# A change to a kernel

A Trainium2 kernel in Tile. Each change is traced through the code before it is run; then its result is given, and at the end why.

## The inputs

From the reference program:

~~~python
D_MODEL = 2048
BATCH = 1
SEQ = 256
DEPTH = 2
N_MIXERS = 4
N_HEADS = 16
HEAD_DIM = D_MODEL // N_HEADS
ROPE_THETA = 500000.0
ROPE_FRACTION = 4
Q_BLOCK = 128
RMS_EPS = 1e-6
FFN_HIDDEN = ((8 * D_MODEL + 3 * 256 - 1) // (3 * 256)) * 256
MLA_Q_LORA = D_MODEL // 4
MLA_KV_LORA = D_MODEL // 4
MLA_NOPE = HEAD_DIM
MLA_ROPE = HEAD_DIM // 2
MLA_V = HEAD_DIM
IDX_HEADS = 16
IDX_DIM = 64
IDX_TOPK = 256
DIFF_HEADS = N_HEADS
DIFF_DIM = HEAD_DIM // 2
POS_OFFSET_MAX = 1024
kernel_name = 'hybrid_mla_dsa_diff_fox_trunk'
~~~

The reference program's inputs, by name, type and shape:

~~~text
x: float32 [1, 256, 2048]
c: float32 [1, 2048]
positions: int32 [1, 256]
ln_mix_g: float32 [2, 2048]
ln_ffn_g: float32 [2, 2048]
ada_w: float32 [2, 2048, 12288]
ada_b: float32 [2, 12288]
ffn_w_gate_up: float32 [2, 2048, 11264]
ffn_w_down: float32 [2, 5632, 2048]
mla_w_in: float32 [1, 2048, 1088]
mla_q_a_g: float32 [1, 512]
mla_kv_a_g: float32 [1, 512]
mla_w_q_b: float32 [1, 512, 3072]
mla_w_kv_b: float32 [1, 512, 4096]
mla_q_g: float32 [1, 192]
mla_k_g: float32 [1, 192]
mla_w_out: float32 [1, 2048, 2048]
dsa_w_in: float32 [1, 2048, 7248]
dsa_q_g: float32 [1, 128]
dsa_k_g: float32 [1, 128]
dsa_idx_k_g: float32 [1, 64]
dsa_w_out: float32 [1, 2048, 2048]
diff_w_in: float32 [0, 2048, 6144]
diff_q_g: float32 [0, 64]
diff_k_g: float32 [0, 64]
diff_lambda_q1: float32 [0, 64]
diff_lambda_k1: float32 [0, 64]
diff_lambda_q2: float32 [0, 64]
diff_lambda_k2: float32 [0, 64]
diff_subln_g: float32 [0, 128]
diff_w_out: float32 [0, 2048, 2048]
fox_w_in: float32 [0, 2048, 8208]
fox_b_f: float32 [0, 16]
fox_q_g: float32 [0, 128]
fox_k_g: float32 [0, 128]
fox_w_out: float32 [0, 2048, 2048]
~~~

## The kernel

This version passes the check below. Parts that the changes do not touch are left out, as marked.

~~~python
# ... lines 1 to 5 stand in the diff
from concourse._compat import with_exitstack
from concourse.masks import make_identity
F32 = mybir.dt.float32
F32R = mybir.dt.float32r
I32 = mybir.dt.int32
AF = mybir.ActivationFunctionType
ALU = mybir.AluOpType
AX = mybir.AxisListType
P = 128
T = 256
D = 2048
NK = D // P
HID = 5632
NH = 16
EPS = 1e-6
THETA = 500000.0
# ... lines 22 to 28 stand in the diff
HFA = 1
NHP = HP
LATED = 2
LATE = 2
CHUNKS = ((0, 4), (4, 4), (8, 4), (12, 4))
SHARE = {(k, j): (1, 3, 5) for k in (0, 4, 8, 12) for j in (0, 1)}
STEPS = 4
# ... lines 36 to 41 stand in the diff
    x_in, c_in, pos_in, ln_mix, ln_ffn, ada_w, ada_b, w_gu, w_dn,
    m_in, m_qag, m_kvag, m_qb, m_kvb, m_qg, m_kg, m_out,
    d_in, d_qg, d_kg, d_ikg, d_out, out,
):
# ... lines 46 to 58 stand in the diff
        return f"{s}_{uid[0]}"
    def misc():
# ... lines 61 to 73 stand in the diff
    S.activation(condT, pc[:, 0:16], AF.Silu)
    vrows = const.tile([P, P], F32, name="vrows")
    G.memset(vrows, 0.0)
    vT = const.tile([P, P], F32, name="vT")
    lnT = {("mix", 0): 0, ("mix", 1): 16, ("ffn", 0): 32, ("ffn", 1): 48}
    qagT, kvagT = vT[:, 64:68], vT[:, 68:72]
    gq_m = const.tile([P, 1], F32, name="gq_m")
    gq_d = const.tile([P, 1], F32, name="gq_d")
    def load_vectors():
        r0 = 0
        for ap, n in ((ln_mix.rearrange("l (k p) -> (l k) p", p=P), 32),
                      (ln_ffn.rearrange("l (k p) -> (l k) p", p=P), 32),
# ... lines 86 to 92 stand in the diff
        V.tensor_copy(vT, pv[:, 0:P])
        V.tensor_tensor(gq_m, vT[:, 72:73], vT[:, 73:74], op=ALU.mult)
        V.tensor_tensor(gq_d, vT[:, 74:75], vT[:, 75:76], op=ALU.mult)
        V.memset(gq_d[0:32, :], 1.0)
    cmask = const.tile([P, 384], F32, name="cmask")
    G.memset(cmask, 0.0)
    G.affine_select(cmask[:, 0:128], cmask[:, 0:128], pattern=[[-1, 128]],
                    compare_op=ALU.is_ge, fill=NEG, base=0, channel_multiplier=1)
    G.affine_select(cmask[:, 128:384], cmask[:, 128:384], pattern=[[-1, 256]],
                    compare_op=ALU.is_ge, fill=NEG, base=128, channel_multiplier=1)
    xs = [const.tile([P, D], F32, name=f"x{tt}") for tt in range(2)]
    ssq = const.tile([P, 2, 4], F32, name="ssq")
    ada_src = ["oT"]
    def raw_tile():
        return wp.tile([P, 1024], F32, tag="raw", name=nm("raw"), bufs=5)
    def ada_raw():
# ... lines 109 to 151 stand in the diff
                if t in pe:
                    PE.matmul(row[0:1, 0:w], condT[:, k:k + 1], raw[:, kk, :],
# ... lines 154 to 160 stand in the diff
        finish(acc)
    def ada_cols(layer, sec, which, kind, c0, pe=(), w=512):
        key = (layer, which, kind)
        if key not in aT:
            aT[key] = const.tile([P, NK], F32, name=nm("modT"))
        dst = aT[key]
        def finish(acc):
            n = w // P
            k0 = c0 // P
            if TRF(layer, which, k0):
                tot = st.tile([P, 8], F32, tag="tot", name=nm("tot"))[:, 0:n]
                for j0 in range(0, n, 4):
                    ps = misc()
                    for j in range(4):
                        PE.transpose(ps[:, j * P:(j + 1) * P], acc[:, (j0 + j) * P:(j0 + j + 1) * P], ident)
                    V.tensor_reduce(tot[:, j0:j0 + 4], ps.rearrange("p (j c) -> p j c", j=4), op=ALU.add, axis=AX.X)
            else:
                tot = misc()[:, 0:n]
                for j in range(n):
                    PE.matmul(tot[:, j:j + 1], acc[:, j * P:(j + 1) * P], ones[:, 0:1], start=True, stop=True)
            if kind == "a":
                l0 = lnT[(which, layer)] + k0
                V.scalar_tensor_tensor(dst[:, k0:k0 + n], tot, 1.0, vT[:, l0:l0 + n], op0=ALU.add, op1=ALU.mult)
            else:
                V.tensor_copy(dst[:, k0:k0 + n], tot)
        return ada_tiles(layer, sec * D + c0, w, finish, pe)
    def ada_gate(layer, sec, q, split=True):
        def finish(acc):
            t = sb.tile([P, 512], F32, tag="gB", name=nm("gB"), bufs=4)
            ps = misc()
            if split:
                w = wp.tile([P, 1024], F32R, tag="whi", name=nm("gsplit"))
                S.activation(w[:, 0:512], acc, AF.Copy)
                V.tensor_tensor(w[:, 512:1024], acc, w[:, 0:512].bitcast(F32), op=ALU.subtract)
                PE.matmul(ps, ones_r, w[:, 0:512], start=True, stop=False)
                PE.matmul(ps, ones_r, w[:, 512:1024], start=False, stop=True)
            else:
                PE.matmul(ps, ones, acc, start=True, stop=True)
            S.activation(t, ps, AF.Copy)
            gB[(layer, sec, q)] = t
        return ada_tiles(layer, sec * D + q * 512, 512, finish)
    class Stream:
        def __init__(self):
            self.jobs, self.rate, self.credit = [], 0.0, 0.0
        def start(self, jobs, rate):
            self.jobs, self.rate, self.credit = list(jobs), rate, 0.0
        def step(self):
            while self.jobs:
                try:
                    next(self.jobs[0])
                    return True
                except StopIteration:
                    self.jobs.pop(0)
            return False
        def tick(self):
            self.credit += self.rate
            while self.credit >= 1.0:
                self.credit -= 1.0
                self.step()
        def drain(self):
            while self.step():
                pass
    ada = Stream()
    def gate_jobs(layer, sec):
        return [ada_gate(layer, sec, q, (layer, sec) in SPLITG) for q in range(4)]
    def col_jobs(layer, sec, which, kind):
        return [ada_cols(layer, sec, which, kind, g * 512) for g in range(4)]
    def rstd(v, n, scale, out_ap):
        h = st.tile([P, 16], F32, tag="rs_h", name=nm("rs_h"))[:, 0:n]
        t = st.tile([P, 16], I32, tag="rs_t", name=nm("rs_t"))[:, 0:n]
        g = st.tile([P, 16], F32, tag="rs_g", name=nm("rs_g"))[:, 0:n]
        p = st.tile([P, 16], F32, tag="rs_p", name=nm("rs_p"))[:, 0:n]
        V.tensor_scalar(h, v, scale * 0.5, EPS * 0.5, op0=ALU.mult, op1=ALU.add)
        V.tensor_scalar(t, h.bitcast(I32), 1, None, op0=ALU.logical_shift_right)
        V.tensor_scalar(t, t, -1.0, float(0x5EF759DF - 2 ** 31), op0=ALU.mult, op1=ALU.add)
        y = t.bitcast(F32)
        V.tensor_tensor(g, y, y, op=ALU.mult)
        V.tensor_tensor(g, g, h, op=ALU.mult)
        V.scalar_tensor_tensor(y, g, -1.50088, y, op0=ALU.add, op1=ALU.mult)
        V.tensor_tensor(g, y, y, op=ALU.mult)
        V.tensor_tensor(g, g, h, op=ALU.mult)
# ... lines 242 to 248 stand in the diff
    def mm3(ps, xh, xl, wh, wl, start, stop):
        PE.matmul(ps, xh, wh, start=start, stop=False)
        PE.matmul(ps, xh, wl, start=False, stop=False)
        PE.matmul(ps, xl, wh, start=False, stop=stop)
    def act_get(tiles, k):
        return tiles[k // 4][0][:, k % 4, :], tiles[k // 4][1][:, k % 4, :]
    def project(acts, src, r0, c0, w=512, nk=NK, late=0):
        banks = [accbank(), accbank()]
        rest = []
        def products(k, ws, tt):
            for kk in range(2):
                ah, al = act_get(acts, k + kk)
                s = slice(tt * P, (tt + 1) * P)
                mm3(banks[tt][:, 0:w], ah[:, s], al[:, s], ws[0][:, kk, :], ws[1][:, kk, :],
                    k + kk == 0, k + kk == nk - 1)
        for k in range(0, nk, 2):
            ws = wload(src[r0 + k * P:r0 + (k + 2) * P, c0:c0 + w], 2, w)
            ada.tick()
            if k >= nk - 2 * late:
                products(k, ws, 0)
                rest.append((k, ws))
                continue
            for kk in range(2):
                ah, al = act_get(acts, k + kk)
                for tt in range(2):
                    s = slice(tt * P, (tt + 1) * P)
                    mm3(banks[tt][:, 0:w], ah[:, s], al[:, s], ws[0][:, kk, :], ws[1][:, kk, :],
                        k + kk == 0, k + kk == nk - 1)
        for k, ws in rest:
            products(k, ws, 1)
        return banks
# ... lines 280 to 293 stand in the diff
        xn = []
        for tt in range(2):
            t = sb.tile([P, 512], F32, tag="xn", name=nm("xn"), bufs=4)
            xv = xs[tt][:, g * 512 + j0 * P:g * 512 + j1 * P]
            if xn_act:
                S.activation(t[:, j0 * P:j1 * P], xv, AF.Copy, scale=r[:, tt:tt + 1])
            else:
                V.tensor_scalar(t[:, j0 * P:j1 * P], xv, r[:, tt:tt + 1], None, op0=ALU.mult)
            xn.append(t)
        for j in range(j0, j1, 2):
            ps = misc()
            for jj in range(2):
                for tt in range(2):
                    PE.transpose(ps[:, jj * T + tt * P:jj * T + (tt + 1) * P],
                                 xn[tt][:, (j + jj) * P:(j + jj + 1) * P], ident)
            for jj in range(2):
                k = g * 4 + j + jj
                pp = ps[:, jj * T:(jj + 1) * T]
                S.activation(hi[:, j + jj, :], pp, AF.Identity, scale=at[:, k:k + 1], bias=bt[:, k:k + 1])
                hf = sb.tile([P, T], F32, tag="hf", name=nm("hf"))
                if k % hf_act or hf_act == 1:
                    S.activation(hf, pp, AF.Identity, scale=at[:, k:k + 1], bias=bt[:, k:k + 1])
                else:
                    V.tensor_scalar(hf, pp, at[:, k:k + 1], bt[:, k:k + 1], op0=ALU.mult, op1=ALU.add)
                V.tensor_tensor(lo[:, j + jj, :], hf, hi[:, j + jj, :].bitcast(F32), op=ALU.subtract)
        return hi, lo
    def residual(ps, tt, nb, layer, sec, stats, final=False):
        y = sb.tile([P, 512], F32, tag="xn", name=nm("y"), bufs=4)
        g = gB[(layer, sec, nb)]
        xb = xs[tt][:, nb * 512:(nb + 1) * 512]
# ... lines 324 to 330 stand in the diff
            sumsq(xb, 512, ssq[:, tt, nb:nb + 1])
    gbc = const.tile([P, 256], F32, name="gbc")
    cs = const.tile([P, 2, 2, 32], F32, name="cs")
# ... lines 334 to 351 stand in the diff
        ang = sb.tile([P, 2, 32], F32, tag="hf", name="ang")
        for tt in range(2):
            V.tensor_scalar(ang[:, tt, :], invf, pos_f[:, tt:tt + 1], None, op0=ALU.mult)
        TWO_PI = 2.0 * math.pi
# ... lines 356 to 359 left out
        for i, shift in enumerate((math.pi / 2, 0.0)):
            u = sb.tile([P, 2, 32], F32, tag="ropet", name=nm("rr_u"))
            n = sb.tile([P, 2, 32], F32, tag="ropet", name=nm("rr_n"))
            V.tensor_scalar(n, ang, 1.0 / TWO_PI, shift / TWO_PI, op0=ALU.mult, op1=ALU.add)
            V.tensor_scalar(n, n, MAGIC, None, op0=ALU.add)
            V.tensor_scalar(n, n, -MAGIC, None, op0=ALU.add)
            V.scalar_tensor_tensor(u, n, -c1, ang, op0=ALU.mult, op1=ALU.add)
            V.scalar_tensor_tensor(u, n, -c2, u, op0=ALU.mult, op1=ALU.add)
            V.scalar_tensor_tensor(u, n, -c3, u, op0=ALU.mult, op1=ALU.add)
            if shift:
                V.tensor_scalar(u, u, shift, None, op0=ALU.add)
            V.tensor_scalar(u, u, -3.1415925, 3.1415925, op0=ALU.max, op1=ALU.min)
            S.activation(cs[:, i], u, AF.Sin)
    def rope_table(name, half, gcol):
        a = const.tile([P, 2, 2 * half], F32, name=name + "A")
        b = const.tile([P, 2, 2 * half], F32, name=name + "B")
        step = 32 // half
        for tt in range(2):
            cc, ss = cos[:, tt, ::step], sin[:, tt, ::step]
            if gcol is None:
# ... lines 380 to 390 left out
    def rope(src, dst, tab, tt, half, nh):
        a, b = tab
        w = 2 * half
        t = sb.tile([P, 128], F32, tag="ropet", name=nm("ropet"))
        t = t[:, 0:nh * w].rearrange("p (h d) -> p h d", h=nh)
        ab = a[:, tt:tt + 1, :].to_broadcast([P, nh, w])
        b1 = b[:, tt:tt + 1, 0:half].to_broadcast([P, nh, half])
        b2 = b[:, tt:tt + 1, half:w].to_broadcast([P, nh, half])
        V.tensor_tensor(t[:, :, 0:half], src[:, :, half:w], b1, op=ALU.mult)
        V.tensor_tensor(t[:, :, half:w], src[:, :, 0:half], b2, op=ALU.mult)
        V.tensor_tensor(dst[:, :, 0:w], src[:, :, 0:w], ab, op=ALU.mult)
        V.tensor_tensor(dst[:, :, 0:w], dst[:, :, 0:w], t, op=ALU.add)
    def rope2(src, dst, tab, half, nh):
        a, b = tab
        w = 2 * half
        t = sb.tile([P, 2, nh, w], F32, tag="ropet2", name=nm("ropet2"), bufs=1)
        ab = a.unsqueeze(2).to_broadcast([P, 2, nh, w])
        bb = b.unsqueeze(2).to_broadcast([P, 2, nh, w])
        V.tensor_tensor(t[:, :, :, 0:half], src[:, :, :, half:w], bb[:, :, :, 0:half], op=ALU.mult)
        V.tensor_tensor(t[:, :, :, half:w], src[:, :, :, 0:half], bb[:, :, :, half:w], op=ALU.mult)
# ... lines 411 to 428 left out
        V.tensor_tensor(mx, mx, nsc, op=ALU.mult)
# ... lines 430 to 448 left out
        V.tensor_tensor(o_lo, po, o_hi.bitcast(F32), op=ALU.subtract)
    def out_proj(oT, src, layer):
        for nb in range(4):
            banks = project(oT, src, 0, nb * 512, late=LATE if nb == 3 else 0)
            for tt in range(2):
                residual(banks[tt], tt, nb, layer, 2, True)
    def ffn(layer, acts, final, first=None):
        gu, dn = w_gu[layer], w_dn[layer]
        for part, groups in enumerate(((0, 1, 2, 3), (4, 5, 6, 7), (8, 9, 10))):
            gT = []
            for j in groups:
                bg, bu = first if first and j == 0 else (project(acts, gu, 0, j * 512), None)
                sg = []
                for tt in range(2):
                    t = sb.tile([P, 512], F32, tag="xn", name=nm("sg"), bufs=4)
                    S.activation(t, bg[tt], AF.Silu)
                    sg.append(t)
                if bu is None:
                    bu = project(acts, gu, 0, HID + j * 512)
                hi, lo = pair_tiles("oT")
                for tt in range(2):
                    V.tensor_tensor(sg[tt], bu[tt], sg[tt], op=ALU.mult)
                    ps = misc()
                    for i in range(4):
                        PE.transpose(ps[:, i * P:(i + 1) * P], sg[tt][:, i * P:(i + 1) * P], ident)
                    pv = ps.rearrange("p (c t) -> p c t", c=4)
                    s = slice(tt * P, (tt + 1) * P)
                    S.activation(hi[:, :, s], pv, AF.Copy)
                    V.tensor_tensor(lo[:, :, s], pv, hi[:, :, s].bitcast(F32), op=ALU.subtract)
                gT.append((hi, lo))
            if part == 0:
                yield
            last = part == 2
            for nb in range(4):
                banks = project(gT, dn, groups[0] * 512, nb * 512, nk=4 * len(groups),
                                late=LATED if last and nb == 3 else 0)
                for tt in range(2):
                    residual(banks[tt], tt, nb, layer, 5, last, final=last and final)
# ... lines 487 to 489 left out
    def w_in_tile(kp, c0):
        return wload(m_in[kp * 2 * P:(kp + 1) * 2 * P, c0:c0 + 512], 2, 512)
# ... lines 492 to 503 left out
            mm3(tailb[:, 0:T], w[0][:, kk, :], w[1][:, kk, :], act[0][:, k % 4, :], act[1][:, k % 4, :],
                k == 0, k == NK - 1)
    def chunk_ada(k0, n):
        for ji, (sec, kind) in enumerate(((1, "a"), (0, "b"))):
# ... lines 508 to 514 stand in the diff
    for i, _ in enumerate(work[0]):
        if i == VEC_AT:
            load_vectors()
        if i == X_AT:
            load_x()
        if i == ROT_AT:
            build_rotary()
    r = norm_stats()
    for ci, (k0, n) in enumerate(CHUNKS):
# ... lines 524 to 526 left out
        nxt = work[ci + 1] if ci + 1 < len(work) else iter(())
        tiles = [(kp, banks, c0) for kp in range(k0 // 2, (k0 + n) // 2) for banks, c0 in ((cqb, 0), (ckb, 512))]
        if k0 + n == NK:
            tiles.sort(key=lambda t: t[2])
        for kp, banks, c0 in tiles:
            w = w_in_tile(kp, c0)
            for _ in range(STEPS):
# ... lines 534 to 536 left out
        for _ in nxt:
            pass
    def ffn0_cols(g, w=512):
        return [ada_cols(0, 4, "ffn", "a", g * 512, (), w),
                ada_cols(0, 3, "ffn", "b", g * 512, (), w)]
    ada.start(gate_jobs(0, 2) + ffn0_cols(0, 1024) + ffn0_cols(2), 1.0)
    ada_src[0] = "hT"
    ones_r = const.tile([P, P], F32R, name="ones_r")
# ... lines 545 to 551 stand in the diff
            for tt in range(2):
                sumsq(banks[tt], 512, v[:, tt:tt + 1])
            rstd(v, 2, 1.0 / 512, r)
            hi, lo = pair_tiles("hT")
            cn = []
            for tt in range(2):
                t = sb.tile([P, 512], F32, tag="xn", name=nm("xn"), bufs=4)
                S.activation(t, banks[tt], AF.Copy, scale=r[:, tt:tt + 1])
                cn.append(t)
            for j in range(0, 4, 2):
                ps = misc()
                for jj in range(2):
                    for tt in range(2):
                        PE.transpose(ps[:, jj * T + tt * P:jj * T + (tt + 1) * P],
                                     cn[tt][:, (j + jj) * P:(j + jj + 1) * P], ident)
                for jj in range(2):
                    pp, g = ps[:, jj * T:(jj + 1) * T], gT[:, j + jj:j + jj + 1]
                    S.activation(hi[:, j + jj, :], pp, AF.Copy, scale=g)
# ... lines 570 to 574 left out
        tail_sb = sb.tile([P, T], F32, tag="hf", name="tail_m")
        S.activation(tail_sb, tailb[:, 0:T], AF.Copy)
        pk = misc()
        for tt in range(2):
            PE.transpose(pk[:, tt * P:(tt + 1) * P], tail_sb[:, tt * P:(tt + 1) * P], ident)
        kpe = const.tile([P, 2, 64], F32, name="kpe")
        kpe_ss = const.tile([P, 2], F32, name="kpe_ss")
        for tt in range(2):
            src = pk[:, tt * P + 64:(tt + 1) * P]
            sumsq(src, 64, kpe_ss[:, tt:tt + 1])
            rope(src.rearrange("p (h d) -> p h d", h=1), kpe[:, tt:tt + 1, :], tabk, tt, 32, 1)
    msc = const.tile([P, 2, 1], F32, name="msc")
    dsc = const.tile([P, 2, 1], F32, name="dsc")
    for i, sgn in enumerate((1.0, -1.0)):
        G.memset(msc[:, i, :], sgn * 192 ** -0.5)
        G.memset(dsc[:, i, :], sgn * 128 ** -0.5)
    oT = []
    for hp in range(8):
        if hp % 2 == 0:
            oT.append(pair_tiles("oT"))
# ... lines 595 to 601 stand in the diff
            q_r = sb.tile([P, 2, 2, 64], F32, tag="q_r", name=nm("q_r"), bufs=1)
            k_r = sb.tile([P, 2, 2, 64], F32, tag="k_r", name=nm("k_r"), bufs=1)
            for tt in range(2):
                S.activation(q_s[:, tt], qb[tt][:, 0:384].rearrange("p (h d) -> p h d", h=2), AF.Copy)
            for tt in range(2):
                S.activation(kv[:, tt], kb[tt].rearrange("p (h d) -> p h d", h=2), AF.Copy)
# ... lines 608 to 614 left out
            V.tensor_tensor(kss, kss, kpe_ss.unsqueeze(2).to_broadcast([P, 2, 2]), op=ALU.add)
            r8 = st.tile([P, 2, 4], F32, tag="r8", name=nm("r8"))
            rstd(v8.rearrange("p a b -> p (a b)"), 8, 1.0 / 192, r8.rearrange("p a b -> p (a b)"))
            rk = r8[:, 1, :].rearrange("p (t h) -> p t h", t=2)
            for tt in range(2):
                for h in range(2):
                    S.activation(kv[:, tt, h, 0:128], kv[:, tt, h, 0:128], AF.Copy, scale=rk[:, tt, h:h + 1])
            V.tensor_tensor(k_r, kpe.unsqueeze(2).to_broadcast([P, 2, 2, 64]),
                            rk.unsqueeze(3).to_broadcast([P, 2, 2, 64]), op=ALU.mult)
            rope2(q_s, q_r, tabq, 32, 2)
            qs = st.tile([P, 2, 4], F32, tag="qs", name=nm("qs"))
            V.tensor_tensor(qs, r8[:, 0:1, :].to_broadcast([P, 2, 4]), msc.to_broadcast([P, 2, 4]), op=ALU.mult)
            qs = qs.rearrange("p s (h t) -> p s h t", h=2)
            pqn, pkn, prr = misc(), misc(), misc()
            for tt in range(2):
                for h in range(2):
                    c = h * T + tt * P
                    PE.transpose(pqn[:, c:c + P], q_s[:, tt, h, 64:192], ident)
                    PE.transpose(pkn[:, c:c + P], kv[:, tt, h, 0:128], ident)
                PE.transpose(prr[:, tt * P:(tt + 1) * P], q_r[:, tt].rearrange("p h d -> p (h d)"), ident)
                PE.transpose(prr[:, T + tt * P:T + (tt + 1) * P], k_r[:, tt].rearrange("p h d -> p (h d)"), ident)
            qrT = sb.tile([P, 4, T], F32, tag="qT4", name=nm("qrT"), bufs=1)
            knT = sb.tile([P, 3, T], F32, tag="kT4", name=nm("knT"), bufs=1)
            G.memset(qrT[64:128, 2, :], 0.0)
            G.memset(qrT[0:64, 3, :], 0.0)
            S.activation(qrT[:, 0:2, :], pqn.rearrange("p (h t) -> p h t", h=2), AF.Copy, scale=gq_m)
            S.activation(knT[:, 0:2, :], pkn.rearrange("p (h t) -> p h t", h=2), AF.Copy)
            for h in range(2):
                rows = slice(h * 64, h * 64 + 64)
                S.activation(qrT[rows, 2 + h, :], prr[rows, 0:T], AF.Copy)
            S.activation(knT[:, 2, :], prr[:, T:2 * T], AF.Copy)
            hh = (hp % 2) * 2
            attention([[(qrT[:, h, :], knT[:, h, :]), (qrT[:, 2 + h, :], knT[:, 2, :])] for h in range(2)],
                      [(kv[:, 0, h, 128:256], kv[:, 1, h, 128:256]) for h in range(2)], qs[:, 0], qs[:, 1], cmask,
                      oT[-1][0][:, hh:hh + 2, :], oT[-1][1][:, hh:hh + 2, :])
    ada.rate = 1.0
    out_proj(oT, m_out, 0)
# ... lines 652 to 658 stand in the diff
            first = ([accbank(), accbank()], [accbank(), accbank()])
        for g in range(4):
            if cols and g == 0:
                ada.start(cols, 1.5)
            if cols and g == 3:
                ada.drain()
            acts.append(norm_group(r, g, aT[(layer, "ffn", "a")], aT[(layer, "ffn", "b")], xn_act=bool(cols) and g in XNA, hf_act=HFA if cols else 2))
            if cols:
                for kp in range(2):
                    rows = slice((g * 4 + kp * 2) * P, (g * 4 + kp * 2 + 2) * P)
                    for banks, c0 in zip(first, (0, HID)):
                        wh, wl = wload(w_gu[layer][rows, c0:c0 + 512], 2, 512)
# ... lines 671 to 678 left out
        f = ffn(layer, acts, final, first)
# ... lines 680 to 682 left out
        for _ in f:
# ... lines 684 to 687 left out
    r = norm_stats()
# ... lines 689 to 703 left out
    tail_sb = sb.tile([P, T], F32, tag="hf", name="tail_d")
    S.activation(tail_sb, tailb[:, 0:T], AF.Copy)
    pk = misc()
    for tt in range(2):
        PE.transpose(pk[:, tt * P:(tt + 1) * P], tail_sb[:, tt * P:(tt + 1) * P], ident)
    iw = const.tile([P, 2, 16], F32, name="iw")
    ik = sb.tile([P, 2, 128], F32, tag="hf", name="ik")
    ikss = st.tile([P, 2], F32, tag="ikss", name="ikss", bufs=1)
    ikr = st.tile([P, 2], F32, tag="ikr", name="ikr", bufs=1)
    for tt in range(2):
# ... lines 714 to 716 left out
    for tt in range(2):
        t = sb.tile([P, 64], F32, tag="ikn", name=nm("ikn"))
# ... lines 719 to 723 left out
    for tt in range(2):
        PE.transpose(pk2[:, tt * P:(tt + 1) * P], ik[:, tt, :], ident)
    ikT = const.tile([P, T], F32, name="ikT")
    V.tensor_copy(ikT, pk2[:, 0:T])
    score = const.tile([P, 384], F32, name="score")
    V.tensor_copy(score, cmask)
    rng = (slice(0, 128), slice(128, 384))
    for ib in range(2):
        banks = project(acts, d_in, 0, 6144 + ib * 512)
        iqT = sb.tile([P, 4, T], F32, tag="qT4", name=nm("iqT"), bufs=1)
        iq = sb.tile([P, 2, 8, 64], F32, tag="q4", name=nm("iq"))
        for tt in range(2):
            S.activation(iq[:, tt], banks[tt].rearrange("p (h d) -> p h d", h=8), AF.Copy)
        rope2(iq, iq, tabi, 8, 8)
        for j in range(0, 4, 2):
            ps = misc()
            for jj in range(2):
                for tt in range(2):
                    PE.transpose(ps[:, jj * T + tt * P:jj * T + (tt + 1) * P],
                                 iq[:, tt].rearrange("p h d -> p (h d)")[:, (j + jj) * P:(j + jj + 1) * P], ident)
            V.tensor_copy(iqT[:, j:j + 2, :], ps.rearrange("p (c t) -> p c t", c=2))
        for h in range(8):
# ... lines 746 to 748 left out
            PE.matmul(ps[:, 0:128], q[:, 0:128], ikT[rows, 0:128], start=True, stop=True)
            PE.matmul(ps[:, 128:384], q[:, 128:256], ikT[rows, :], start=True, stop=True)
            rl = sb.tile([P, 384], F32, tag="pT", name=nm("rl"), bufs=3)
            S.activation(rl, ps[:, 0:384], AF.Relu, scale=0.125)
            for tt in range(2):
                V.scalar_tensor_tensor(score[:, rng[tt]], rl[:, rng[tt]], iw[:, tt, ib * 8 + h:ib * 8 + h + 1],
                                       score[:, rng[tt]], op0=ALU.mult, op1=ALU.add)
    smask = const.tile([P, 384], F32, name="smask")
    for tt in range(2):
        for it in range(TOPK // 8):
            m8 = st.tile([P, 8], F32, tag="m8", name=nm("m8"))
            V.max(m8, score[:, rng[tt]])
            V.match_replace(score[:, rng[tt]], m8, score[:, rng[tt]], -3e38)
    V.tensor_scalar(smask, score, -2e38, NEG, op0=ALU.is_gt, op1=ALU.mult)
    V.tensor_tensor(smask, smask, cmask, op=ALU.min)
    oT = []
    for g in range(4):
        oT.append(pair_tiles("oT"))
        q4 = sb.tile([P, 2, 4, 128], F32, tag="q4", name=nm("q4"))
        k4 = sb.tile([P, 2, 4, 128], F32, tag="k4", name=nm("k4"))
        v4t = sb.tile([P, 2, 4, 128], F32, tag="v4t", name=nm("v4t"), bufs=1)
        v16 = st.tile([P, 2, 8], F32, tag="v16", name=nm("v16"))
        r16 = st.tile([P, 2, 8], F32, tag="r16", name=nm("r16"))
        def evac(banks, dst):
# ... lines 773 to 779 stand in the diff
                    sumsq(k4[:, tt, h, :], 128, v16[:, 1, tt * 4 + h:tt * 4 + h + 1])
            rstd(v16[:, 1, :], 8, 1.0 / 128, r16[:, 1, :])
            rope2(k4, k4, tabk, 16, 4)
            for tt in range(2):
# ... lines 784 to 790 stand in the diff
                    sumsq(q4[:, tt, h, :], 128, v16[:, 0, h * 2 + tt:h * 2 + tt + 1])
            rope2(q4, q4, tabq, 16, 4)
            rstd(v16[:, 0, :], 8, 1.0 / 128, r16[:, 0, :])
            qs = st.tile([P, 2, 8], F32, tag="qs8", name=nm("qs8"))
            V.tensor_tensor(qs, r16[:, 0:1, :].to_broadcast([P, 2, 8]), dsc.to_broadcast([P, 2, 8]), op=ALU.mult)
        vb = project(acts, d_in, 0, 4096 + g * 512)
        evac(vb, v4t)
        qT = sb.tile([P, 4, T], F32, tag="qT4", name=nm("qT4"), bufs=1)
        kT = sb.tile([P, 4, T], F32, tag="kT4", name=nm("kT4"), bufs=1)
        for j in range(0, 4, 2):
            pq, pk = misc(), misc()
            for jj in range(2):
                for tt in range(2):
                    c = jj * T + tt * P
                    PE.transpose(pq[:, c:c + P], q4[:, tt, j + jj, :], ident)
                    PE.transpose(pk[:, c:c + P], k4[:, tt, j + jj, :], ident)
            S.activation(qT[:, j:j + 2, :], pq.rearrange("p (h t) -> p h t", h=2), AF.Copy, scale=gq_d)
# ... lines 808 to 812 left out
                      qs[:, 0, h0 * 2:h0 * 2 + 4].rearrange("p (h t) -> p h t", h=2),
                      qs[:, 1, h0 * 2:h0 * 2 + 4].rearrange("p (h t) -> p h t", h=2), smask,
                      oT[-1][0][:, h0:h0 + 2, :], oT[-1][1][:, h0:h0 + 2, :])
    out_proj(oT, d_out, 1)
# ... lines 817 to 822 stand in the diff
_OUTS = [((1, 256, 2048), 'float32')]
def kernel(**inputs):
    import numpy as _np
    import concourse.bacc as _bacc
    import concourse.tile as _tile
    from concourse import mybir as _mybir
    from concourse.bass_utils import run_bass_kernel_spmd as _run
    nc = _bacc.Bacc("TRN2", target_bir_lowering=False, num_devices=1)
    arrays, args = {}, []
    for name in _INS:
        a = _np.ascontiguousarray(inputs[name])
        arrays[f"in_{name}_dram"] = a
        args.append(nc.dram_tensor(f"in_{name}_dram", a.shape, _mybir.dt.from_np(a.dtype), kind="ExternalInput").ap())
    for i, (shape, dtype) in enumerate(_OUTS):
        dt = _mybir.dt.from_np(_np.dtype(dtype))
        args.append(nc.dram_tensor(f"out_{i}_dram", shape, dt, kind="ExternalOutput").ap())
    with _tile.TileContext(nc) as tc:
        trunk_kernel(tc, *args)
    r = _run(nc, [arrays], core_ids=[0])
    return r.results[0]["out_0_dram"]
~~~

## The check

Each version is built for the chip and then run in the instruction-level simulator with its race detector on. The run must end, and the outputs must be finite and agree with the reference within bounds. A version can fail by a data race, a semaphore race, a deadlock, NaN or inf, wrong values, a read of memory that it has not written, or a refusal by the build. The simulator fills memory that was never written with NaN and refuses most reads of bytes that still belong to an earlier tile. Tile gives a tile its slot at its first write; tiles of one tag take their slots in the order in which the code first writes them, while other ready work may be reordered; a deadlock over slots is found when the kernel is built. The race detector takes semaphore waits and drains, with what follows from them, as order. Queue order serves between TensorE's matmuls and transposes, except in the row-tile case below; on another engine it does not order a compute instruction's write after an earlier compute instruction's read, whatever the distance. It also counts as data races, when nothing orders them, two engines on one PSUM bank and 32-partition quadrant, reads included; two matmuls from different row tiles of one tiling mode into one bank and quadrant; and two Pool instructions in which different Q7 cores both read or both write the same 16 partitions, the cores being counted from each operand's start partition. A wait on an engine's compute instruction covers its earlier compute instructions. Most reads of SBUF or PSUM bytes last written under another tensor's name are refused, padding included.

## Change 1, to the kernel above

~~~diff
--- before.py
+++ after.py
@@ -1,5 +1,8 @@
+import heapq
 import math
 from contextlib import ExitStack
+import einops
+import numpy as np
 import concourse.bass as bass
 import concourse.tile as tile
 from concourse import mybir
@@ -22,7 +25,6 @@
 NEG = -1e30
 TOPK = 64
 HP = 400
-HELD = (3, 3)
 TRF = lambda l, w, k: l == 1 or w == "ffn"
 SPLITG = ((1, 2), (0, 5), (1, 5))
 XNA = (0, 1, 2, 3)
@@ -36,6 +38,254 @@
 X_AT = 8
 VEC_AT = 3
 ROT_AT = 8
+class VTile:
+    def __init__(self, pool, shape, dtype, tag, bufs, name):
+        self.pool, self.shape, self.dtype = pool, tuple(shape), dtype
+        self.tag, self.bufs, self.name = tag, bufs, name
+        self.free = 1
+        for n in self.shape[1:]:
+            self.free *= n
+        self.grain = 1 if self.free <= 256 else 16
+        self.writes, self.reads = [], []
+        self.ops = []
+        self.real = None
+    def get(self):
+        if self.real is None:
+            kw = {"tag": self.tag} if self.tag else {}
+            if self.bufs is not None:
+                kw["bufs"] = self.bufs
+            self.real = self.pool.real.tile(list(self.shape), self.dtype, name=self.name, **kw)
+        return self.real
+class VA:
+    def __init__(self, tile, ids, chain):
+        self.tile, self.ids, self.chain = tile, ids, chain
+        self._box = self._real = None
+    @property
+    def shape(self):
+        return self.ids.shape
+    def _to(self, ids, step):
+        return VA(self.tile, ids, self.chain + (step,))
+    def __getitem__(self, k):
+        return self._to(self.ids[k], lambda a: a[k])
+    def rearrange(self, pattern, **kw):
+        return self._to(einops.rearrange(self.ids, pattern, **kw), lambda a: a.rearrange(pattern, **kw))
+    def bitcast(self, dt):
+        return self._to(self.ids, lambda a: a.bitcast(dt))
+    def unsqueeze(self, i):
+        return self._to(np.expand_dims(self.ids, i), lambda a: a.unsqueeze(i))
+    def to_broadcast(self, shape):
+        return self._to(np.broadcast_to(self.ids, shape), lambda a: a.to_broadcast(shape))
+    def box(self):
+        if self._box is None:
+            f = self.tile.free
+            first, last = int(self.ids.flat[0]), int(self.ids[(-1,) * self.ids.ndim])
+            cells = np.unique((self.ids[0].ravel() % f) // self.tile.grain)
+            mask = 0
+            for c in cells.tolist():
+                mask |= 1 << c
+            self._box = (first // f, last // f, mask)
+        return self._box
+    def get(self):
+        if self._real is None:
+            a = self.tile.get()
+            for step in self.chain:
+                a = step(a)
+            self._real = a
+        return self._real
+def meets(a, b):
+    return a[0] <= b[1] and b[0] <= a[1] and bool(a[2] & b[2])
+class VPool:
+    def __init__(self, rec, real, bufs, psum=False):
+        self.rec, self.real, self.bufs, self.psum = rec, real, bufs, psum
+        self.lines = {}
+    def tile(self, shape, dtype, tag="", name="", bufs=None):
+        t = VTile(self, shape, dtype, tag, bufs, name)
+        self.lines.setdefault(tag or name, []).append(t)
+        return VA(t, np.arange(t.shape[0] * t.free).reshape(t.shape), ())
+class Op:
+    __slots__ = ("seq", "eng", "call", "args", "kw", "prio", "hold", "lat", "bytes", "reads", "writes", "deps", "order",
+                 "start", "end", "seen", "kind", "why", "binds")
+def elems(v):
+    n = 1
+    for k in v.shape[1:]:
+        n *= k
+    return n
+class Recorder:
+    def __init__(self):
+        self.ops, self.boosts = [], [0]
+    def add(self, eng, kind, call, args, kw, writes, reads, hold, lat, nbytes=0):
+        op = Op()
+        op.seq, op.eng, op.kind, op.call, op.args, op.kw = len(self.ops), eng, kind, call, args, kw
+        op.prio = op.seq - self.boosts[-1]
+        op.hold, op.lat, op.bytes = hold, lat, nbytes
+        op.writes, op.reads = writes, reads
+        op.deps, op.order = {}, {}
+        for v, w in [(v, False) for v in reads] + [(v, True) for v in writes]:
+            t, box = v.tile, v.box()
+            if w and eng == "PE":
+                box = (box[0], box[1], -1)
+            for o, b in t.writes:
+                if o is not op and meets(b, box):
+                    op.deps[o.seq] = o
+            if w:
+                for o, b in t.reads:
+                    if o is not op and meets(b, box):
+                        op.deps[o.seq] = o
+                covers = lambda b: box[0] <= b[0] and b[1] <= box[1] and b[2] & ~box[2] == 0
+                t.writes = [x for x in t.writes if not covers(x[1]) or x[1][2] == -1] + [(op, box)]
+                t.reads = [x for x in t.reads if not covers(x[1])]
+            else:
+                t.reads.append((op, box))
+            if not t.ops or t.ops[-1] is not op:
+                t.ops.append(op)
+        self.ops.append(op)
+        return op
+    def boost(self, offset):
+        rec = self
+        class Ctx:
+            def __enter__(self):
+                rec.boosts.append(offset)
+            def __exit__(self, *a):
+                rec.boosts.pop()
+        return Ctx()
+def is_psum(v):
+    return v.tile.pool.psum
+class Engine:
+    def __init__(self, rec, name, real):
+        self.rec, self.name, self.real = rec, name, real
+    def __getattr__(self, method):
+        def record(*args, **kw):
+            every = list(args) + list(kw.values())
+            views = [a for a in every if isinstance(a, VA)]
+            out = args[0]
+            writes = [v for v in (out, kw.get("accum_out")) if isinstance(v, VA)]
+            reads = [v for v in views if v is not out and v is not kw.get("accum_out")]
+            if method == "dma_start":
+                v = views[0]
+                nbytes = elems(v) * v.shape[0] * 4
+                hold, lat = (90, 0) if self.name == "SP" else (300, 0)
+                if not isinstance(out, VA):
+                    reads, writes = [views[0]], []
+                self.rec.add(self.name, "dma", getattr(self.real, method), args, kw, writes, reads, hold, lat, nbytes)
+                return
+            hold, lat = cost(self.name, method, args, kw, reads)
+            self.rec.add(self.name, method, getattr(self.real, method), args, kw, writes, reads, hold, lat)
+        return record
+def cost(eng, method, args, kw, reads):
+    n = elems(args[0])
+    scalars = sum(1 for v in reads[1:] if elems(v) == 1)
+    if eng == "PE":
+        if method == "transpose":
+            return 109, 240
+        if args[1].tile.dtype == F32R:
+            return 13.3 + n / 2.4, 260
+        return max(224.0, 4 * n / 2.4 + 10), 240
+    if eng == "DVE":
+        if method in ("max", "match_replace"):
+            return 75 + 1.04 * elems(args[2] if method == "match_replace" else args[1]), 150
+        if method == "tensor_reduce":
+            return 70 + 1.04 * elems(args[1]), 150
+        if method == "tensor_tensor_reduce":
+            return 75 + 1.04 * n, 240
+        if method in ("tensor_tensor", "scalar_tensor_tensor"):
+            return 70 + 62 * scalars + 1.04 * n, 150
+        if method in ("tensor_scalar", "tensor_copy"):
+            fast = not any(is_psum(v) for v in reads)
+            return 70 + 62 * scalars + (0.53 if fast else 1.04) * n, 150
+        return 90 + 1.04 * n, 150
+    if eng == "ACT":
+        src = args[1]
+        hold = (50 if is_psum(src) else 95) + 0.834 * n + 93 * scalars
+        if kw.get("accum_out") is not None:
+            hold += 92
+        return hold, 190
+    return 200 + 1.1 * n, 200
+DMA_RATE = 350.0
+DMA_FIRST, DMA_LAST = 900.0, 1300.0
+def link(rec, pools):
+    for pool in pools:
+        for line in pool.lines.values():
+            line = sorted((t for t in line if t.ops), key=lambda t: t.ops[0].seq)
+            held = []
+            for i, t in enumerate(line):
+                first = t.ops[0]
+                if i:
+                    o = line[i - 1].ops[0]
+                    if o is not first:
+                        first.order[o.seq] = o
+                if len(held) == (t.bufs if t.bufs is not None else pool.bufs):
+                    old = min(held, key=lambda x: x.ops[-1].seq)
+                    if old.ops[-1].seq >= first.seq:
+                        raise RuntimeError(f"no buffer for {t.name}")
+                    held.remove(old)
+                    for o in old.ops:
+                        first.deps[o.seq] = o
+                held.append(t)
+def place(rec):
+    ops = rec.ops
+    follow = [[] for _ in ops]
+    left = [0] * len(ops)
+    ready = [0.0] * len(ops)
+    for op in ops:
+        for o in op.deps.values():
+            follow[o.seq].append((op, True))
+        for o in op.order.values():
+            follow[o.seq].append((op, False))
+        left[op.seq] = len(op.deps) + len(op.order)
+        op.why = None
+    engines = ["PE", "DVE", "ACT", "POOL", "SP"]
+    free = dict.fromkeys(engines, 0.0)
+    later = {e: [] for e in engines}
+    now = {e: [] for e in engines}
+    for op in ops:
+        if not left[op.seq]:
+            heapq.heappush(later[op.eng], (0.0, op.prio, op.seq))
+    chan = 0.0
+    done = []
+    while len(done) < len(ops):
+        best = None
+        for e in engines:
+            if now[e]:
+                t = free[e]
+            elif later[e]:
+                t = max(free[e], later[e][0][0])
+            else:
+                continue
+            if best is None or t < best[0]:
+                best = (t, e)
+        if best is None:
+            raise RuntimeError("the order has a cycle")
+        t, e = best
+        while later[e] and later[e][0][0] <= t:
+            _, p, s = heapq.heappop(later[e])
+            heapq.heappush(now[e], (p, s))
+        op = ops[heapq.heappop(now[e])[1]]
+        op.start = t
+        free[e] = t + op.hold
+        op.end = t + op.hold
+        if op.kind == "dma":
+            chan = max(chan, t + DMA_FIRST) + op.bytes / DMA_RATE
+            op.seen = chan + DMA_LAST
+        else:
+            op.seen = op.end + op.lat
+        done.append(op)
+        for f, data in follow[op.seq]:
+            if not data:
+                at = op.start
+            elif f.eng == op.eng and op.kind != "dma":
+                at = op.end
+            else:
+                at = op.seen
+            if at > ready[f.seq]:
+                ready[f.seq], f.why = at, op
+            left[f.seq] -= 1
+            if not left[f.seq]:
+                heapq.heappush(later[f.eng], (ready[f.seq], f.prio, f.seq))
+    return done
+def issue(done):
+    real = lambda a: a.get() if isinstance(a, VA) else a
+    for op in done:
+        op.call(*[real(a) for a in op.args], **{k: real(v) for k, v in op.kw.items()})
 @with_exitstack
 def trunk_kernel(
     ctx: ExitStack, tc: tile.TileContext,
@@ -46,13 +296,18 @@
     nc = tc.nc
     x_in, out = x_in[0], out[0]
     m_in, m_qb, m_kvb, m_out, d_in, d_out = (a[0] for a in (m_in, m_qb, m_kvb, m_out, d_in, d_out))
-    const = ctx.enter_context(tc.tile_pool(name="const", bufs=1))
-    big = ctx.enter_context(tc.tile_pool(name="big", bufs=8))
-    wp = ctx.enter_context(tc.tile_pool(name="wp", bufs=3))
-    sb = ctx.enter_context(tc.tile_pool(name="sb", bufs=2))
-    st = ctx.enter_context(tc.tile_pool(name="st", bufs=4))
-    psa = ctx.enter_context(tc.tile_pool(name="psa", bufs=4, space=bass.MemoryType.PSUM))
-    psm = ctx.enter_context(tc.tile_pool(name="psm", bufs=4, space=bass.MemoryType.PSUM))
+    rec = Recorder()
+    pools = []
+    def pool(name, bufs, **kw):
+        pools.append(VPool(rec, ctx.enter_context(tc.tile_pool(name=name, bufs=bufs, **kw)), bufs, bool(kw)))
+        return pools[-1]
+    const = pool("const", 1)
+    big = pool("big", 8)
+    wp = pool("wp", 3)
+    sb = pool("sb", 2)
+    st = pool("st", 4)
+    psa = pool("psa", 4, space=bass.MemoryType.PSUM)
+    psm = pool("psm", 4, space=bass.MemoryType.PSUM)
     uid = [0]
     def nm(s):
         uid[0] += 1
@@ -61,13 +316,14 @@
         return psm.tile([P, 512], F32, tag="ms", name=nm("ms"))
     def accbank():
         return psa.tile([P, 512], F32, tag="acc", name=nm("acc"))
-    V, S, G, PE = nc.vector, nc.scalar, nc.gpsimd, nc.tensor
+    V, S, G, PE, Q = (Engine(rec, n, e) for n, e in (("DVE", nc.vector), ("ACT", nc.scalar), ("POOL", nc.gpsimd),
+                                                     ("PE", nc.tensor), ("SP", nc.sync)))
     ident = const.tile([P, P], F32, name="ident")
-    make_identity(nc, ident)
+    rec.add("POOL", "identity", lambda a: make_identity(nc, a), (ident,), {}, [ident], [], 2500, 200)
     ones = const.tile([P, P], F32, name="ones")
     G.memset(ones, 1.0)
     crow = sb.tile([16, P], F32, tag="ropet", name="crow")
-    nc.sync.dma_start(crow, c_in[0].rearrange("(k p) -> k p", p=P))
+    Q.dma_start(crow, c_in[0].rearrange("(k p) -> k p", p=P))
     pc = misc()
     PE.transpose(pc[:, 0:16], crow, ident[0:16, 0:16])
     condT = const.tile([P, NK], F32, name="condT")
@@ -86,7 +342,7 @@
                       (m_qag[0].rearrange("(k p) -> k p", p=P), 4),
                       (m_kvag[0].rearrange("(k p) -> k p", p=P), 4),
                       (m_qg[:, 64:192], 1), (m_kg[:, 64:192], 1), (d_qg, 1), (d_kg, 1)):
-            nc.scalar.dma_start(vrows[r0:r0 + n, :], ap)
+            S.dma_start(vrows[r0:r0 + n, :], ap)
             r0 += n
         pv = misc()
         PE.transpose(pv[:, 0:P], vrows, ident)
@@ -109,43 +365,31 @@
         if ada_src[0] == "raw":
             return raw_tile()
         return big.tile([P, 1024], F32, tag=ada_src[0], name=nm("araw"))
-    held = [0]
     def wload(src, r, w):
         n = r * w
         raw = raw_tile()
-        nc.sync.dma_start(raw[:, 0:n].rearrange("p (k c) -> p k c", k=r),
+        Q.dma_start(raw[:, 0:n].rearrange("p (k c) -> p k c", k=r),
                           src.rearrange("(k p) c -> p k c", p=P))
         hi = wp.tile([P, 1024], F32R, tag="whi", name=nm("whi"))
         lo = wp.tile([P, 1024], F32R, tag="wlo", name=nm("wlo"))
         S.activation(hi[:, 0:n], raw[:, 0:n], AF.Copy)
         V.tensor_tensor(lo[:, 0:n], raw[:, 0:n], hi[:, 0:n].bitcast(F32), op=ALU.subtract)
-        if held[0]:
-            held[0] -= 1
-            after_chain()
         return (hi[:, 0:n].rearrange("p (k c) -> p k c", k=r),
                 lo[:, 0:n].rearrange("p (k c) -> p k c", k=r))
     aT = {}
     gB = {}
-    fence = [None]
-    def last_inst():
-        return nc.cur_bb.bb.instructions[-1]
-    def after_chain():
-        if fence[0] is not None:
-            tc.add_manual_dep(last_inst(), fence[0].name,
-                              mybir.DependencyInfo(mybir.DependencyClass.NoSync, mybir.DependencyReason.DATA),
-                              reason="long vector work waits for short chains")
     acc_tags, acc_n = [("ada", "v4t")], [0]
     def ada_tiles(layer, c0, w, finish, pe=()):
         tags = acc_tags[0]
         acc_n[0] += 1
         acc = sb.tile([P, 1024], F32, tag=tags[acc_n[0] % len(tags)], name=nm("ada"), bufs=1)[:, 0:w]
         G.memset(acc, 0.0)
-        nc.sync.dma_start(acc[0:1, :], ada_b[layer:layer + 1, c0:c0 + w])
+        Q.dma_start(acc[0:1, :], ada_b[layer:layer + 1, c0:c0 + w])
         row = misc() if pe else None
         nk = 1024 // w
         for t in range(NK // nk):
             raw = ada_raw().rearrange("p (k c) -> p k c", k=nk)
-            nc.sync.dma_start(raw, ada_w[layer, t * nk * P:(t + 1) * nk * P, c0:c0 + w]
+            Q.dma_start(raw, ada_w[layer, t * nk * P:(t + 1) * nk * P, c0:c0 + w]
                               .rearrange("(k p) c -> p k c", p=P))
             for kk in range(nk):
                 k = t * nk + kk
@@ -154,7 +398,6 @@
                               start=k == pe[0] * nk, stop=k == pe[-1] * nk + nk - 1)
                 else:
                     V.scalar_tensor_tensor(acc, raw[:, kk, :], condT[:, k:k + 1], acc, op0=ALU.mult, op1=ALU.add)
-                    after_chain()
             yield
         if pe:
             V.tensor_tensor(acc[0:1, :], acc[0:1, :], row[0:1, 0:w], op=ALU.add)
@@ -242,7 +485,6 @@
         V.tensor_scalar(p, g, 1.5, -2.5, op0=ALU.mult, op1=ALU.add)
         V.tensor_tensor(p, p, g, op=ALU.mult)
         V.scalar_tensor_tensor(out_ap, p, 1.875, y, op0=ALU.add, op1=ALU.mult)
-        fence[0] = last_inst()
     def sumsq(src, n, acc_ap):
         j = sb.tile([P, 512], mybir.dt.bfloat16, tag="junk", name=nm("junk"), bufs=1)
         S.activation(j[:, 0:n], src, AF.Square, accum_out=acc_ap)
@@ -280,14 +522,13 @@
     def pair_tiles(tag):
         return (big.tile([P, 4, T], F32R, tag=tag, name=nm(tag)),
                 big.tile([P, 4, T], F32R, tag=tag, name=nm(tag)))
-    def norm_stats(h=0):
+    def norm_stats():
         v = st.tile([P, 2], F32, tag="nv", name=nm("nv"))
         r = st.tile([P, 2], F32, tag="nr", name=nm("nr"))
-        with tc.high_priority(offset=NHP):
+        with rec.boost(NHP):
             for tt in range(2):
                 V.tensor_reduce(v[:, tt:tt + 1], ssq[:, tt, :], op=ALU.add, axis=AX.X)
                 rstd(v[:, tt:tt + 1], 1, 1.0 / D, r[:, tt:tt + 1])
-        held[0] = h
         return r
     def norm_group(r, g, at, bt, j0=0, j1=4, pair=None, xn_act=False, hf_act=2):
         hi, lo = pair or pair_tiles("hT")
@@ -324,7 +565,7 @@
         V.tensor_tensor(y, ps, g, op=ALU.mult)
         if final:
             V.tensor_tensor(y, y, xb, op=ALU.add)
-            nc.sync.dma_start(out[tt * P:(tt + 1) * P, nb * 512:(nb + 1) * 512], y)
+            Q.dma_start(out[tt * P:(tt + 1) * P, nb * 512:(nb + 1) * 512], y)
             return
         V.tensor_tensor(xb, xb, y, op=ALU.add)
         if stats:
@@ -334,18 +575,18 @@
     cos, sin = cs[:, 0], cs[:, 1]
     def build_rotary():
         pos_i = const.tile([P, 2], I32, name="pos_i")
-        nc.scalar.dma_start(pos_i, pos_in[0].rearrange("(t p) -> p t", p=P))
+        S.dma_start(pos_i, pos_in[0].rearrange("(t p) -> p t", p=P))
         pos_f = const.tile([P, 2], F32, name="pos_f")
         V.tensor_copy(pos_f, pos_i)
         invf = const.tile([P, 32], F32, name="invf")
         for j in range(32):
             G.memset(invf[:, j:j + 1], float(THETA ** (-j / 32.0)))
         grow = sb.tile([1, 256], F32, tag="hf", name="grow")
-        nc.scalar.dma_start(grow[:, 0:64], m_qg[:, 0:64])
-        nc.scalar.dma_start(grow[:, 64:128], m_kg[:, 0:64])
-        nc.scalar.dma_start(grow[:, 128:160], d_qg[:, 0:32])
-        nc.scalar.dma_start(grow[:, 160:192], d_kg[:, 0:32])
-        nc.scalar.dma_start(grow[:, 192:256], d_ikg)
+        S.dma_start(grow[:, 0:64], m_qg[:, 0:64])
+        S.dma_start(grow[:, 64:128], m_kg[:, 0:64])
+        S.dma_start(grow[:, 128:160], d_qg[:, 0:32])
+        S.dma_start(grow[:, 160:192], d_kg[:, 0:32])
+        S.dma_start(grow[:, 192:256], d_ikg)
         gps = misc()
         PE.matmul(gps[:, 0:256], ones[0:1, :], grow, start=True, stop=True)
         V.tensor_copy(gbc, gps[:, 0:256])
@@ -508,7 +749,7 @@
             yield from ada_cols(0, sec, "mix", kind, k0 * P, SHARE[(k0, ji)], n * P)
     def load_x():
         for tt in range(2):
-            nc.sync.dma_start(xs[tt], x_in[tt * P:(tt + 1) * P, :])
+            Q.dma_start(xs[tt], x_in[tt * P:(tt + 1) * P, :])
             for nb in range(4):
                 sumsq(xs[tt][:, nb * 512:(nb + 1) * 512], 512, ssq[:, tt, nb:nb + 1])
     work = [chunk_ada(k0, n) for k0, n in CHUNKS]
@@ -545,7 +786,7 @@
     V.tensor_copy(ones_r, ones)
     tabq = rope_table("mq", 32, 0)
     tabk = rope_table("mk", 32, 64)
-    with tc.high_priority(offset=HP):
+    with rec.boost(HP):
         def lora(banks, gT):
             v = st.tile([P, 2], F32, tag="lv", name=nm("lv"))
             r = st.tile([P, 2], F32, tag="lr", name=nm("r4"))
@@ -595,7 +836,7 @@
         qb = project(cqT, m_qb, 0, hp * 384, w=384, nk=4)
         kb = project(ckvT, m_kvb, 0, hp * 512, nk=4)
         ada.rate = 1.5
-        with tc.high_priority(offset=HP):
+        with rec.boost(HP):
             v8 = st.tile([P, 2, 4], F32, tag="v8", name=nm("v8"))
             q_s = sb.tile([P, 2, 2, 192], F32, tag="q4", name=nm("q_s"))
             kv = sb.tile([P, 2, 2, 256], F32, tag="k4", name=nm("kv"))
@@ -652,7 +893,7 @@
     ada.drain()
     def run_ffn(layer, jobs0, jobs1, final, cols=None):
         ada_src[0] = "raw"
-        r = norm_stats(HELD[layer])
+        r = norm_stats()
         first = None
         acts = []
         if cols:
@@ -773,7 +1014,7 @@
             for tt in range(2):
                 S.activation(dst[:, tt], banks[tt].rearrange("p (h d) -> p h d", h=4), AF.Copy)
         kb = project(acts, d_in, 0, 2048 + g * 512)
-        with tc.high_priority(offset=HP):
+        with rec.boost(HP):
             evac(kb, k4)
             for tt in range(2):
                 for h in range(4):
@@ -784,7 +1025,7 @@
                 rk = r16[:, 1, tt * 4:tt * 4 + 4].unsqueeze(2)
                 V.tensor_tensor(k4[:, tt], k4[:, tt], rk.to_broadcast([P, 4, 128]), op=ALU.mult)
         qb = project(acts, d_in, 0, g * 512)
-        with tc.high_priority(offset=HP):
+        with rec.boost(HP):
             evac(qb, q4)
             for tt in range(2):
                 for h in range(4):
@@ -817,6 +1058,9 @@
     ada.drain()
     acc_tags[0] = ("ada", "v4t")
     run_ffn(1, gate_jobs(1, 5), [], True)
+    link(rec, pools)
+    with tc.manual_schedule():
+        issue(place(rec))
 _INS = ['x', 'c', 'positions', 'ln_mix_g', 'ln_ffn_g', 'ada_w', 'ada_b', 'ffn_w_gate_up', 'ffn_w_down',
         'mla_w_in', 'mla_q_a_g', 'mla_kv_a_g', 'mla_w_q_b', 'mla_w_kv_b', 'mla_q_g', 'mla_k_g', 'mla_w_out',
         'dsa_w_in', 'dsa_q_g', 'dsa_k_g', 'dsa_idx_k_g', 'dsa_w_out']
~~~

### Trace

1. Hunks, in the diff's order.
- Imports: `heapq`, `einops`, `numpy`.
- `HELD` removed.
- New classes `VTile`, `VA`, `VPool`, `Recorder`, `Engine`, and `cost`, `link`, `place`, `issue`. These record instructions, reorder them and replay them.
- Seven pools wrapped in `VPool`, same `bufs` (const 1, big 8, wp 3, sb 2, st 4, psa 4, psm 4).
- `V, S, G, PE, Q` become recorders; `make_identity` is recorded as one POOL op writing `ident`.
- `nc.sync.dma_start` becomes `Q.dma_start` and `nc.scalar.dma_start` becomes `S.dma_start` (crow, vrows, raw, acc, ada_w, out, pos_i, grow, xs).
- `held`, `fence`, `last_inst`, `after_chain` and their calls removed.
- `norm_stats(h)` loses `h`; `tc.high_priority` becomes `rec.boost`.
- Tail: `link(rec, pools)`, then `issue(place(rec))` inside `tc.manual_schedule()`.

2. Removed block. The only edges that go are the `add_manual_dep` calls of class `NoSync` ("long vector work waits for short chains"). They carry no semaphore wait and no data. Tile still derives semaphores from the replayed calls. What matters now is whether the issued order keeps every data dependency of the recorded order, because Tile treats the issued order as the program.

3. Classification in `record`: `out = args[0]`, `writes` holds `out` and `accum_out`, and `reads = [v for v in views if v is not out ...]`. Can an in-place op lose its read edge? In `V.scalar_tensor_tensor(acc, raw[:, kk, :], condT[...], acc, ...)` the second `acc` is `out`, so it is dropped from the reads. As a write it still meets every entry in `t.writes` and `t.reads`, so it follows `G.memset(acc, 0.0)`, the bias DMA on partition 0, and the previous accumulate. With separate slices, as in `V.match_replace(score[:, rng[tt]], m8, score[:, rng[tt]], ...)`, both are recorded and `o is not op` avoids a self edge. The output store has a DRAM `out`, so `reads, writes = [views[0]], []` makes `y` a read.

4. Boxes. `ids` is `arange(partitions * free)`. The partition range comes from the first and last id, and the mask from `ids[0]`.
- `h.bitcast(I32)` and `hi.bitcast(F32)` keep 4-byte elements, so unchanged ids are right.
- `qrT[64:128, 2, :]` has free 1024 and grain 16, giving partitions 64..127 and cells 32..47. The memset there and the activation on `qrT[0:64, 2, :]` are disjoint, and a reader of `qrT[:, 2, :]` meets both.
- `cos[:, tt, ::step]` lies on `cs` (free 128, grain 1), so it is exact.
- `to_broadcast` keeps dim 0 at P.

5. Can `covers` drop a live write because of grain 16? That needs two partial writes sharing a cell in a tile of free above 256.
- `tot[:, j:j + 1]` on a misc bank is a PE write and gets mask −1. The clause `or x[1][2] == -1` keeps all n of them, so the reader waits on every one.
- `rope2(iq, iq, tabi, 8, 8)`: `t` has free 2·8·16 = 256, grain 1, exact. `dst[..., 0:16]` on `iq` sits at multiples of 64, which are whole cells.
- For half 16 with nh 4, `t` is also 256. For half 32 with nh 2 it is 256 again.
- `q_s` slices fall at 64 and 192, `kv` at 128, `score` at 128.
- Even on a shared cell, the dropping write took a dependency on the dropped entry first, so order carries transitively. The suspicion closes on the `op.deps[o.seq] = o` lines ahead of the pruning.

6. PSUM groups. Every PE write meets all earlier writes and reads of that tile on overlapping partitions. In `project`, `mm3` for k = 0 (`start=True`), k = 8 and k = 15 (`stop`) on `banks[0]` therefore chain in recorded order, and `banks[1]` may interleave in another tile. The Trainium skill, PSUM page, states that a first matmul clears the written bits of its whole bank on the quadrants written. It warns that two groups open at once in one bank and quadrant cannot both use `first_mm`. Chaining per tile keeps the passing order inside each bank, including `ps[:, 0:128]` followed by `ps[:, 128:384]`. Readers on ACT and DVE of one bank are unordered in `place`. Their serialisation rests on Tile's same-bank tracking, which sees the same tiles as before.

7. `link` and slot counts. Lines are keyed by `tag or name`, sorted by first op. A tile raises "no buffer" if all held tiles outlive its first op in recorded order. The passing version first writes a tag's tiles in code order, so that condition could have been a slot deadlock there.
- `pqn, pkn, prr` take 3 of 4 misc banks.
- `whi` with `late=2`: `rest` holds 2 tiles, and `ada.tick()` may add `gsplit` as the third. In `out_proj` at nb = 3, k = 12 holds one tile and k = 14 takes the second, then a tick runs. A `gsplit` written at the k = 12 tick has finished before k = 14, so at most 3 are live.
- `held` uses the new tile's `bufs`; the printed uses of "xn" (4), "raw" (5), "v4t" (1) and "qT4" (1) agree per tag.
- `const` tiles have distinct names and form lines of one.

8. Issued order against real slots. A tile's first op depends on all ops of the evicted tile and follows the previous tile's first op through `order`. All edges point to lower `seq`, so `place` has no cycle. `done` is topological, and when `get()` creates a real tile, at most `bufs` − 1 others of the tag have ops still to come. The Tile rule on first-write order is met, because `tile()` calls and first writes now come in the same order. Which free slot the builder picks under `manual_schedule` is not printed. Any slot it hands over has its earlier accesses earlier in the issued order.

9. State invisible to access patterns. `V.max(m8, ...)` and `match_replace` pass through `m8`, which is tracked. The Trainium skill, VectorE page, describes the match pair and the accumulator read as two instructions each. Each pair comes from a single call, so it stays adjacent in replay. `sumsq` calls chain on the one `junk` buffer through `link`.

10. Wrapper coverage. `cost` takes `elems(args[0])`, `args[1].tile` for matmul and ACT, and `args[2]` for `match_replace`. All printed calls pass views positionally there. `G.affine_select` keywords are non-view values and are replayed unchanged. `Engine(rec, n, e)` binds correctly, and `bool(kw)` marks PSUM pools. `VTile.get` omits `tag` for unnamed tags and passes the explicit `name`. Lines 411 to 448 (attention) and other ranges are left out, so their use of view methods is not traced. Tiles, shapes and pools are unchanged, so space does not grow.

11. Weighing. No certain fault appears in the printed lines. The riskiest new access is the first write into a reused slot after reordering, for example a `raw` or `ms` tile. The line `first.deps[o.seq] = o` in `link` closes it. Residual risks are a build error in the wrapper or in `manual_schedule`, a slot deadlock at build, and a missed same-bank order. The version should pass.

Verdict before the run: it passes the check (chance of passing: 69 in 100).

### Result

The version deadlocked.

~~~text
DeadlockException: Deadlock detected!
Tile qrT_362_212 (needed by I-213, InstMemset from kernel.py::288) is waiting for a slot of tag 'qT4' of pool 'sb' (bufs=1); all of that tag's slots are held by qrT_302_199.
If the tiles on a line above must be live at the same time, raise bufs= for their tag or give some of them another tag.
  line 1083, in kernel: with _tile.TileContext(nc) as tc:
~~~

## Trying a fix

The message says that the memset I-213 needs a slot for `qrT_362_212`, while `qrT_302_199` holds the only `qT4` slot. `link` puts the slot edges on `first = t.ops[0]` alone. For a `qrT` tile that is `G.memset(qrT[64:128, 2, :], 0.0)`. The second memset, on `qrT[0:64, 3, :]`, meets no box of the first, so it has no edge at all and `place` may issue it as soon as POOL is free. `VTile.get` then creates the later tile before the older one's activations and matmuls are issued. Change 1 set this off with the `first.deps` and `first.order` lines. Every op of a tile has to follow its recorded first op. One loop in `link` supplies this for all tags, such as `iq`, `rope` tiles and `hi` pairs, without touching each writer.

~~~diff
--- before.py
+++ after.py
@@ -210,4 +210,6 @@
             for i, t in enumerate(line):
                 first = t.ops[0]
+                for o in t.ops[1:]:
+                    o.order[first.seq] = first
                 if i:
                     o = line[i - 1].ops[0]
~~~

With the loop, the recorded first op is also the first one issued, so it creates the real tile after every op of the evicted tile. At most `bufs` - 1 older tiles of a tag are then unfinished, which is 0 for `qT4`. All new edges run to a lower `seq`, so no cycle arises, and no space is added. What remains is a fault hidden behind the build error, in same-bank order or in the left-out lines; that risk is moderate. Chance of passing: 80 in 100.

The patched version passed the check.

The run confirms that tying each tile's later ops to its recorded first op removes the slot deadlock; the patched version was not run on a chip. The patch cures the fault and keeps the recorder and its reordering. It gives up only the freedom of an op to precede its tile's first op, which const tiles and tiles that reuse no slot did not need to lose.

## Why change 1 failed

The rule that decides the case is Tile's: a tile takes its slot at its first write in the issued program, whichever write the recorder had listed first. With `bufs=1`, every op of the holder has to be able to finish before that write, so none of them may need that write or anything issued behind it on its engine. The kernel before the change handed its calls to Tile in code order, so each `qrT` was first written after all ops of its predecessor. The fault is an impossible issue order.

On a chip. The build stops while the instructions are being ordered, so no program exists and nothing reaches a chip.

The trace in hindsight. Step 8 went wrong: "when `get()` creates a real tile, at most `bufs` − 1 others of the tag have ops still to come". It assumed that `t.ops[0]` is also the first op issued for the tile. Step 4 held the evidence: it found the memset on `qrT[64:128, 2, :]` disjoint from another writer of `qrT`, yet never asked what orders such a writer. The next printed line, `G.memset(qrT[0:64, 3, :], 0.0)`, has no reads and its `left` is 0, so `heapq.heappush(later[op.eng], (0.0, op.prio, op.seq))` makes it ready at once. Step 8's claim that `tile()` calls and first writes come in the same order holds, because `get()` calls `tile()` at the first issued op, but that does not free a slot whose holder still has ops to come. Step 11 closed the slot risk on `first.deps[o.seq] = o`, which covers one op per tile, and listed the slot deadlock only as residual.

To carry over. When a change reorders recorded instructions and ties slot reuse to a tile's first recorded op, list the tile's other writers that overlap no earlier write of that tile, whether or not they read other tiles. Memsets on disjoint slices are the plainest case, since they read nothing and are ready at once. Check that each is ordered, directly or through other edges, after the last op of the tile whose slot is to be reused, and look first at tags with `bufs=1`.
